# A change to a kernel

A Trainium2 kernel in raw Bass. Each change is traced through the code before it is run; then its result is given, and at the end why.

## The inputs

From the reference program:

~~~python
D_MODEL = 1024
BATCH = 1
SEQ = 256
DEPTH = 1
HEAD_DIM = 64
RMS_EPS = 1e-6
NEG_INF = -1e30
ATTN_SCALE = HEAD_DIM ** -0.5
POOL_WIDTH = 512
POOL_GROUPS = 4
POOL_GROUP_DIM = POOL_WIDTH // POOL_GROUPS
POOL_WINDOWS = (2, 4, 8, 16)
SWA_Q_HEADS = 8
SWA_KV_HEADS = 2
SWA_GROUP = SWA_Q_HEADS // SWA_KV_HEADS
SWA_WINDOW = 128
SWA_BLOCK = 128
SWA_WIDTH = SWA_Q_HEADS * HEAD_DIM
SWA_KV_WIDTH = SWA_KV_HEADS * HEAD_DIM
MOBA_HEADS = 8
MOBA_BLOCK = 256
MOBA_TOPK = 3
MOBA_Q_CHUNK = 64
MOBA_WIDTH = MOBA_HEADS * HEAD_DIM
N_BRANCH = 3
IN_SIZES = (POOL_WIDTH, POOL_WIDTH,
            SWA_WIDTH, SWA_KV_WIDTH, SWA_KV_WIDTH, SWA_WIDTH,
            MOBA_WIDTH, MOBA_WIDTH, MOBA_WIDTH, MOBA_WIDTH,
            N_BRANCH * D_MODEL)
IN_WIDTH = sum(IN_SIZES)
N_FOX_HEADS = 8
N_SB_HEADS = 8
FOX_WIDTH = N_FOX_HEADS * HEAD_DIM
SB_WIDTH = N_SB_HEADS * HEAD_DIM
N_GROUPS = 4
EXPERTS_PER_GROUP = 4
N_EXPERTS = N_GROUPS * EXPERTS_PER_GROUP
TOP_K_EXPERTS = 2
N_MOD = 6
def setup_inputs(seed=0):
    out = dict(first_inputs(seed))
    for name, value in second_inputs(seed + 1).items():
        if name != "x":
            out[name + "_2"] = value
    return out
def setup_inputs(seed=0):
    import zlib
    import numpy as np
    out = dict(_drawn_inputs(seed))
    spreads = {}
    factors = {'sink_logits': 8.0,
     'ada_b_2': 3.33,
     'norm1_g_2': 8.0,
     'b_forget_2': 8.0,
     'norm2_g_2': 5.529,
     'router_group_b_2': 8.0,
     'router_expert_b_2': 8.0,
     'final_g_2': 2.802}
    for name, (base, spread) in spreads.items():
        noise = np.random.default_rng([zlib.crc32(name.encode()), seed]).standard_normal(out[name].shape)
        drawn = base * np.exp(spread * noise) if base else spread * noise
        out[name] = jnp.asarray(drawn.astype(out[name].dtype))
    for name, factor in factors.items():
        out[name] = (out[name] * factor).astype(out[name].dtype)
    return out
~~~

## The kernel

This version passes the check below. Parts that the changes do not touch are left out, as marked.

~~~python
from contextlib import ExitStack
import numpy as np
import concourse.bass as bass
from concourse import mybir
F32 = mybir.dt.float32
F32R = mybir.dt.float32r
I32 = mybir.dt.int32
ALU = mybir.AluOpType
ACT = mybir.ActivationFunctionType
X = mybir.AxisListType.X
LN_EXP, SILU_SET = "natural_log_exp_and_others", "silu_and_others"
P = 128
T = 256
TT = T // P
D = 1024
KD = D // P
HD = 64
W512 = 512
EPS = 1e-6
NEG = -1e30
N_MOD = 6
# ... lines 22 to 25 left out
SLOTS = 64
PAIRS = N_EXPERTS // 2
WINDOWS = (2, 4, 8, 16)
CHUNK = KD * W512
# ... lines 30 to 36 stand in the diff
IN2 = dict(qa=0, ka=512, va=1024, fa=1536, qb=1544, kb=2056, vb=2568, gate=3080)
VEC = {}
_at = 0
for _name, _n in (("eps", 1), ("norm_g", 8), ("norm1_g", 8), ("norm2_g", 8), ("c", 8), ("pool_scale", 4),
                  ("ada_b", 48), ("b_forget", 1), ("sink", 8), ("router_b", 20)):
    VEC[_name] = slice(_at, _at + _n)
    _at += _n
N_VEC = _at
# ... lines 45 to 51 stand in the diff
N_CON = _at
def constants():
    c = np.zeros((P, N_CON), np.float32)
# ... lines 55 to 68 left out
def plan():
    steps = []
    unit = lambda *u: steps.append(("unit",) + u)
# ... lines 72 to 77 left out
    def heads(todo, n=1):
        for _ in range(n):
            h = todo.pop(0)
# ... lines 81 to 99 stand in the diff
    unit("hT", 0, 1, 0)
    unit("hT", 0, 1, 1)
    unit("tm", "cv", 0)
# ... lines 103 to 111 stand in the diff
    first, last = 0, 16
    todo = list(range(0, 18))
    seq = [(("fm", "bq", 0), 1), (("fm", "bq", 1), 1), (("bkv",), 1), (("mix", 0), 0), (("mix", 1), 0)]
    seq += [(("tm", f"g{i}", t), 2 if (i, t) in ((2, 0), (3, 0), (0, 0)) else 1) for i in (4, 5, 2, 3, 0, 1) for t in range(TT)]
    low_due = None
    for n, (u, entering) in enumerate(seq):
        unit_and_heads(u, entering)
        if low_due:
            steps.append(("y_split_low", low_due))
            low_due = None
        if n == 10:
            steps.append(("y_split", "c"))
            low_due = "c"
# ... lines 125 to 146 stand in the diff
        unit("wout", blk, 0, 0)
        unit("mT", blk, 1, 0)
        unit("mT", blk, 1, 1)
        steps.append(("norm_half", 2 * blk - 1, 0))
        unit("wout", blk, 0, 1)
    steps.append(("mods", 0))
# ... lines 153 to 173 stand in the diff
    unit("FT",)
    first, last = 16, 32
    todo = list(range(16, 34))
    seq = [(("fm", "qb", 1), 1), (("fm", "kb", 0), 1), (("fm", "kb", 1), 2), (("tm", "h0", 0), 1),
           (("tm", "h0", 1), 2), (("tm", "h1", 0), 1), (("tm", "h1", 1), 2), (("tm", "h2", 0), 1),
# ... lines 179 to 209 left out
    split = []
    for s in steps:
        split += [c for c in chunk_of(s) if c[0] != "ada" and c not in split]
    places, before = [], {}
# ... lines 214 to 229 left out
    steps = [x for i, s in enumerate(steps) for x in before.get(i, []) + [s]]
    assert [s[1:] for s in steps if s[0] == "split"] == [(c, q) for c in split for q in PIECES]
    assert [s[1:] for s in steps if s[0] == "split_low"] == [(c, q) for c in split for q in PIECES if q < POOL_FROM]
    chunks = []
    for s in steps:
        for name in chunk_of(s):
            if name not in chunks:
# ... lines 237 to 244 stand in the diff
        return [(step[2],)]
    if step[0] == "unit" and step[1] == "bkv":
        return [("bkv",)]
    if step[0] == "unit" and step[1] == "proj":
        return [("proj", step[2])]
# ... lines 250 to 252 left out
STEPS, CHUNKS = plan()
UNITS = [s[1:] for s in STEPS if s[0] == "unit"]
SILU = ("cz", "bz", "az")
def evictor(u):
    if u[0] in ("tm", "bkv", "fa", "FT") or (u[0] == "fm" and u[1] not in SILU) or (u[0:2] == ("hT", 2) and u[3] == 0):
        return "act"
    return "dve"
def evict_count(u):
# ... lines 261 to 271 stand in the diff
SILU_UNITS = [u for u in UNITS if u[0] == "fm" and u[1] in SILU]
SIGMOIDS = [s for s in STEPS if s[0] == "sigmoid"]
NORMS = [s[1:] for s in STEPS if s[0] == "norm"] + [(4, 0), (4, 1)]
HALF_NORMS = [s[1:] for s in STEPS if s[0] == "norm_half"]
XN_NORMS = [s for s in NORMS if s[0] in (0, 2, 3)]
def two_block_kernel(nc, a, out):
# ... lines 278 to 294 left out
        elif c[0] in IN2:
# ... lines 296 to 301 left out
    with ExitStack() as ctx:
        def sb(name, shape, dt=F32):
            return ctx.enter_context(nc.sbuf_tensor(name, shape, dt))
        def sem(name):
            return ctx.enter_context(nc.semaphore(name))
# ... lines 307 to 312 left out
        shared = dict(hT=[P, KD, T], work=[P, 6656], mixed=[P, 3, 4, T],
                      gates=[P, 24, T], fa_w=[P, KD, 8], fa_hi=[P, KD, 8])
        ring = [two_names(f"ring{i}", [P, CHUNK]) for i in range(RING + 2)]
        hT, work, mixed, gates, fa_w, fa_hi = (two_names(n, shape) for n, shape in shared.items())
# ... lines 317 to 329 stand in the diff
        stat = sb("stat", [P, 10, 9])
# ... lines 331 to 337 stand in the diff
        fox_neg_ident = sb("fox_neg_ident", [8, 8])
        foxT = sb("foxT", [P, TT, 8])
        n_rounds = sb("n_rounds", [P, 1], I32)
# ... lines 341 to 343 left out
        fox = sig[0:8, :, :].rearrange("p h n -> p (h n)").rearrange("p (r t) -> p r t", r=4)
# ... lines 345 to 372 left out
        cs = lambda name: con[:, CON[name]]
        ident, ones = cs("ident"), cs("ones")
# ... lines 375 to 381 stand in the diff
        fin1_loaded = sem("fin1_loaded")
        fin2_loaded = sem("fin2_loaded")
        chunk_loaded = [sem(f"chunk_loaded{s}") for s in range(RING + 2)]
        odd_loaded = [sem(f"odd_loaded{j}") for j in range(DOUBLED)]
        unit_done = sem("unit_done")
# ... lines 387 to 393 stand in the diff
        half_mean_ready = sem("half_mean_ready")
        ms_ready = sem("ms_ready")
# ... lines 396 to 447 left out
        def evicted(u):
            return (act_evicted if evictor(u) == "act" else dve_evicted), evict_count(u)
        def sigmoids(first_tile, block):
            return [n for n, g in enumerate(SIGMOIDS) if g[1] == first_tile][block - 1 if first_tile < 16 else 0] + 1
        def wait_chunk(eng, c):
            n = CHUNKS.index(c)
            eng.wait_ge(chunk_loaded[n % RING], 16 * (n // RING + 1))
            return ring[n % RING][:, :]
# ... lines 456 to 489 left out
                eng.wait_ge(pair_sem(j, odd), half * 16 + 16 * (dense_uses(slot_of(j)) + 1))
        @block.sync
# ... lines 492 to 499 stand in the diff
                wait_slot_free(n)
                src = chunk_source(c)
                dst = ring[n % RING][:, 0:src.shape[1] * src.shape[2]]
                sp.dma_start(dst.rearrange("p (k n) -> p k n", n=src.shape[2]), src)\
                  .then_inc(chunk_loaded[n % RING], 16)
            def load(it, pair, odd, j, first=False):
                name, e = PAIR_LOADS[j]
                if first and not odd and j < RING:
                    wait_slot_free(len(CHUNKS) + j)
                elif first and not odd:
                    assert slot_of(j) == RING + SPLITS.index(("wout", 2, 0)) % 2
                    sp.wait_ge(unit_done, UNITS.index(("wout", 2, 1, 0)) + 1)
                elif first and j == 3:
                    sp.wait_ge(xn_ready, len(XN_NORMS))
                elif first:
                    sp.wait_ge(unit_done, UNITS.index(("wout", 2, 1, 1)) + 1)
                elif j < DOUBLED:
                    sp.wait_ge(gu_done, it * 2 - 3 + j // 2)
                else:
                    sp.wait_ge(down_done, it * 2 - 1 + j - DOUBLED)
                w = a[name][0][bass.ds(pair * 2 + e, 1)].rearrange("e (k p) n -> p (e k) n", p=P)
                at = 0
                for i, part in enumerate(pair_parts(j, odd)):
                    n = part.shape[1]
                    if first and odd and j == 2 and i == 0:
                        sp.wait_ge(unit_done, UNITS.index(("logit", 1)) + 1)
                    if not (first and odd and j == 3 and i in EARLY_PARTS):
                        sp.dma_start(part, w[:, at:at + n]).then_inc(pair_sem(j, odd), 16)
                    at += n
            EARLY_PARTS = (1, 3, 4)
            def load_early(parts):
# ... lines 531 to 533 left out
                for i in parts:
                    at = sum(place.shape[1] for place in places[:i])
                    sp.dma_start(places[i], w[:, at:at + places[i].shape[1]]).then_inc(pair_sem(3, 1), 16)
# ... lines 537 to 540 left out
            def load_rest_of_round(r):
                def step(pair, odd, order):
# ... lines 543 to 552 left out
            sp.wait_ge(unit_done, UNITS.index(("mod", 2 * N_MOD - 1)) + 1)
            load_early(EARLY_PARTS[1:])
            load(0, 0, 0, 1, True)
            sp.wait_ge(scores_masked, 32)
# ... lines 557 to 560 left out
            sp.wait_ge(rounds_ready, 1)
# ... lines 562 to 567 left out
            for t in range(TT):
                for half in range(2):
                    cols = slice(half * W512, (half + 1) * W512)
                    sp.wait_ge(out_ready, 2 * t + half + 1)
                    sp.dma_start(out[0][t * P:(t + 1) * P, cols], x_res[:, t, cols]).then_inc(stored, 16)
            sp.wait_ge(stored, 16 * 2 * TT)
        @block.tensor
        def _(pe):
            def product(out, a, b, start, stop):
                nc.tensor.matmul(out, a[0], b[0], start=start, stop=False, skip_group_check=True)
                nc.tensor.matmul(out, a[0], b[1], start=False, stop=False, skip_group_check=True)
                return nc.tensor.matmul(out, a[1], b[0], start=False, stop=stop, skip_group_check=True)
            def x_parts(k, at, n):
                return as_rounded(hT[:, k, at:at + n]), as_rounded(hT_lo[:, k, at:at + n])
            def parts(c, width):
                hi, lo = (x.rearrange("p (k n) -> p k n", n=width)
# ... lines 584 to 590 stand in the diff
                    else:
                        pe.wait_ge(chunk_split_pool, (SPLIT - POOL_FROM) * m + q - POOL_FROM + 1)
            def unit(n, u, halves):
                b = unit_bank[n % 3]
                if n >= 3 and 0 in halves:
                    pe.wait_ge(*evicted(UNITS[n - 3]))
                kind = u[0]
                if kind == "hT":
                    _, norm, t, half = u
                    pe.wait_ge(xn_ready, XN_NORMS.index(((0, 2, 3)[norm], t)) + 1)
# ... lines 601 to 605 left out
                elif kind in ("fm", "tm", "bkv", "fa"):
                    block2 = kind == "fa" or u[1:2] and (u[1] in IN2 or u[1][0] == "h")
                    pe.wait_ge(*evicted(("hT", 1 if block2 else 0, u[2] if kind == "tm" else 1, 1)))
# ... lines 609 to 636 left out
                elif kind == "mix":
                    pe.wait_ge(pooled_ready, 1)
                    pe.wait_ge(small_loaded, 16 * 3)
                    for j in range(2):
                        g = 2 * u[1] + j
                        last = nc.tensor.matmul(b[:, j * T:(j + 1) * T], pw[:, g, :], pool_a[:, g, :],
# ... lines 643 to 656 stand in the diff
                    pe.wait_ge(y_split_done, Y_SPLITS.index(br) + 1)
                    for k in range(4):
                        wait_piece(n, ("proj", br), k)
                        y = [as_rounded(x[:, k, t * P:(t + 1) * P]) for x in (y_high[br], y_low[br])]
                        last = product(b, y, w(k, half * W512, W512), k == 0, k == 3)
                elif kind == "mT":
                    _, blk, t, half = u
                    pe.wait_ge(*evicted(("proj", "a" if blk == 1 else "s", t, half)))
# ... lines 665 to 667 left out
                elif kind == "wout":
                    _, blk, t, half = u
                    w = parts(("wout", blk, half), W512)
                    pe.wait_ge(*evicted(("mT", blk, t, 1)))
                    for k in range(KD):
                        wait_piece(n, ("wout", blk, half), k // 2)
# ... lines 674 to 680 left out
                elif kind == "logit":
                    t = u[1]
                    for k in range(KD):
                        if k % 4 == 0:
                            pe.wait_ge(*evicted(("hT", 2, t, k // 4)))
                        last = nc.tensor.matmul(b[:, 0:20], hT[:, k, t * P:(t + 1) * P], rt_w[:, k, :],
                                                start=k == 0, stop=k == KD - 1)
                elif kind == "rank":
                    pe.wait_ge(sel_ready, 1)
                    before = cs("before")
# ... lines 691 to 696 left out
                if 1 in halves:
                    last.then_inc(unit_done, 1)
# ... lines 699 to 711 left out
            def wait_operands(h):
                if h in (0, 8, 16, 24):
                    for u in ((("fm", "cq", 1), ("fm", "ck", 1)), (("fm", "bq", 1), ("bkv",)),
                              (("fm", "qa", 1), ("fm", "ka", 1), ("FT",)), (("fm", "qb", 1), ("fm", "kb", 1)))[h // 8]:
                        pe.wait_ge(*evicted(u))
            def scores(h):
# ... lines 718 to 721 left out
                q, k, _ = operands(h)
# ... lines 723 to 730 left out
                else:
                    nc.tensor.matmul(b[:, 0:T], k[:, 0:P], q[:, 0:T], start=True, stop=True)
                    last = nc.tensor.matmul(b[:, T:T + P], k[:, P:T], q[:, P:T], start=True, stop=True)
                last.then_inc(scores_done, 1)
            def turn(h):
                b = trans_bank[h % 2]
# ... lines 737 to 744 stand in the diff
                else:
                    nc.tensor.matmul(b[:, 0:384], cs("suffix"), soft[:, h % 2, :], start=True, stop=False,
                                     skip_group_check=True)
                    last = nc.tensor.matmul(b[:, P:T], ones[:, 0:P], soft[:, h % 2, T:T + P], start=False, stop=True,
                                            skip_group_check=True)
                last.then_inc(pt_done, 1)
            def values(h):
                if h in (0, 8, 16, 24):
                    pe.wait_ge(*evicted((("tm", "cv", 1), ("bkv",), ("tm", "va", 1), ("tm", "vb", 1))[h // 8]))
# ... lines 754 to 756 left out
                _, _, v = operands(h)
                o = o_bank[HD * (h % 2):HD * (h % 2) + HD, :]
                nc.tensor.matmul(o[:, 0:T], v[0], probT[:, h % 2, 0:T], start=True, stop=False,
                                 skip_group_check=True)
                nc.tensor.matmul(o[:, P:T], v[1], probT[:, h % 2, T:T + P], start=False, stop=True,
                                 skip_group_check=True).then_inc(o_done, 1)
            def residual(n):
                t, half = n // 2, n % 2
                nc.tensor.matmul(out_bank[n], ident, x_res[:, t, half * W512:(half + 1) * W512], start=True, stop=True,
                                 skip_group_check=True)
            rank_bank = (len(UNITS) - 1) % 3
            n, begun = 0, False
            for s in STEPS:
                if s == ("unit", "rank"):
                    pe.wait_ge(o_evicted, 16)
                    pe.wait_ge(act_evicted, evict_count([u for u in UNITS if evictor(u) == "act"][-1]))
                    pe.wait_ge(*evicted(("logit", 1)))
# ... lines 774 to 788 left out
            def scatter(t):
                for half in range(2):
                    last = nc.tensor.matmul(out_bank[2 * t + half], combT[:, t * P:(t + 1) * P],
                                            y_pair[:, half * W512:(half + 1) * W512], start=False, stop=True,
                                            skip_group_check=True)
# ... lines 794 to 803 left out
            pe.wait_ge(*evicted(("rank",)))
# ... lines 805 to 862 left out
        def _(act_e):
            links = [0]
            def link(ins):
                links[0] += 1
# ... lines 867 to 874 stand in the diff
                    act_e.dma_start(rt_w[:, :, :], a["router_w"].rearrange("(k p) n -> p k n", p=P)).then_inc(small_loaded, 16)
                act_e.dma_start(gate_rows[:, :, :], a["gate_b"]).then_inc(gate_rows_loaded, 16)
            act_e.dma_start(vec[:, :], a["vec"]).then_inc(vec_loaded, 16)
            act_e.dma_start(con[:, 0:P], a["con"][:, 0:P]).then_inc(ident_loaded, 16)
            nc.scalar.preload_act_table_set(LN_EXP)
            act_e.wait_ge(vec_loaded, 16)
            nc.scalar.activation(c_tmp[:, 0, :], vec[:, VEC["c"]], ACT.Exp, scale=-1.0).then_inc(c_exp, 1)
            def norm_half(n, t):
                if t == 0:
                    nc.scalar.preload_act_table_set(LN_EXP)
                act_e.wait_ge(*evicted(("wout", 1 if n == 1 else 2, t, 0)))
                nc.scalar.activation(junk[:, 0:W512], x_res[:, t, 0:W512], ACT.Square,
                                     accum_out=stat[:, NORMS.index((n, t)), 6:7]).then_inc(half_sumsq_ready, 1)
            def norm(n, t):
# ... lines 889 to 893 left out
                elif n in (1, 3):
                    act_e.wait_ge(*evicted(("wout", 1 if n == 1 else 2, t, 1)))
# ... lines 896 to 906 left out
                if (n, t) in HALF_NORMS:
                    act_e.wait_ge(half_mean_ready, HALF_NORMS.index((n, t)) + 1)
                link(nc.scalar.activation(s[:, 2:3], s[:, 0:1], ACT.Ln, scale=1.0 / D, bias=eps))
                nc.scalar.activation(s[:, 3:4], s[:, 2:3], ACT.Exp, scale=-0.5).then_inc(guess_ready, 1)
            def unit(n, u):
                b = unit_bank[n % 3]
                kind = u[0]
                if evictor(u) == "dve":
                    if kind == "fm":
                        i = SILU_UNITS.index(u)
                        if i >= 2:
                            act_e.wait_ge(*evicted(SILU_UNITS[i - 2]))
                        act_e.wait_ge(unit_done, n + 1)
                        nc.scalar.activation(sig[:, i % 2, :], b, ACT.Sigmoid).then_inc(sig_ready, 1)
                    if u in HI_UNITS:
                        t, half = u[2:]
                        act_e.wait_ge(unit_done, n + 1)
# ... lines 924 to 939 left out
                act_e.wait_ge(unit_done, n + 1)
# ... lines 941 to 965 left out
            def probs(h):
# ... lines 967 to 975 left out
                else:
# ... lines 977 to 980 left out
                    else:
                        act_e.wait_ge(unit_done, UNITS.index(("proj", "a", 1, 1)) + 1)
# ... lines 983 to 985 left out
            def turned(h):
# ... lines 987 to 995 left out
            def sigmoid(first_tile):
                block = 2 if first_tile < 16 and gates_made[0] >= 3 else 1
                units = [u for u in UNITS if u[0] == "tm" and u[1] in [f"{'gh'[block - 1]}{first_tile // 4 + i}" for i in range(2)]]
# ... lines 999 to 1003 left out
                    nc.scalar.preload_act_table_set(LN_EXP)
            gates_made = [0]
# ... lines 1006 to 1012 stand in the diff
                if br == "a":
# ... lines 1014 to 1022 stand in the diff
                    act_e.dma_start(fin_g, a["fin1"]).then_inc(fin1_loaded, 16)
                else:
                    act_e.wait_ge(scores_done, 24)
                    act_e.wait_ge(scores_masked, 24)
                    act_e.dma_start(fin_g, a["fin2"]).then_inc(fin2_loaded, 16)
            def fa_split():
                act_e.wait_ge(small_loaded, 16 * 3)
                nc.scalar.activation(as_rounded(fa_hi[:, :, :]), fa_w[:, :, :], ACT.Copy).then_inc(fa_hi_ready, 1)
            def logf():
# ... lines 1032 to 1034 left out
                nc.scalar.activation(fox[:, 1, :], fox[:, 2, :], ACT.Ln, bias=1.0).then_inc(fox_log, 1)
            n = 0
            for s in STEPS:
                if s[0] == "unit":
                    unit(n, s[1:])
                    n += 1
                elif s[0] == "norm":
# ... lines 1042 to 1049 stand in the diff
                    turned(s[1])
                elif s[0] == "logf":
                    logf()
# ... lines 1053 to 1079 left out
        def _(pool_e):
            for s in STEPS:
                if s[0] == "split" and s[2] >= POOL_FROM:
                    _, c, q = s
                    pool_e.wait_ge(chunk_hi, SPLIT * SPLITS.index(c) + PIECES.index(q) + 1)
# ... lines 1085 to 1088 left out
        def _(dve):
            v = nc.vector
            links = [0]
            def link(ins):
                links[0] += 1
                ins.then_inc(dve_chain, 1)
                dve.wait_ge(dve_chain, links[0])
# ... lines 1096 to 1102 stand in the diff
            def norm_half(n, t):
                s = stat[:, NORMS.index((n, t)), :]
                dve.wait_ge(half_sumsq_ready, HALF_NORMS.index((n, t)) + 1)
                v.tensor_scalar(s[:, 8:9], s[:, 6:7], 1.0 / D, EPS, ALU.mult, ALU.add).then_inc(half_mean_ready, 1)
            def norm(n, t):
# ... lines 1108 to 1111 left out
                if (n, t) in HALF_NORMS:
                    dve.wait_ge(half_mean_ready, HALF_NORMS.index((n, t)) + 1)
                    eps = s[:, 8:9]
                v.tensor_scalar(s[:, 1:2], s[:, 0:1], 1.0 / D, eps, ALU.mult, ALU.add).then_inc(ms_ready, 1)
# ... lines 1116 to 1122 left out
                if n in (1, 4):
                    dve.wait_ge(fin1_loaded if n == 1 else fin2_loaded, 16)
                    x = x_res[:, t, :] if n == 1 else psum[:, 2 * t:2 * t + 2, :].rearrange("p h n -> p (h n)")
                    for half in range(2):
                        cols = slice(half * W512, (half + 1) * W512)
                        v.scalar_tensor_tensor(x_res[:, t, cols], x[:, cols], rstd, fin_g[:, cols], ALU.mult, ALU.mult)\
                         .then_inc(x1_ready if n == 1 else out_ready, 1)
                else:
                    if n == 2:
                        dve.wait_ge(x1_ready, 2 * t + 2)
                    v.tensor_scalar(xn[:, t, :], x_res[:, t, :], rstd, None, ALU.mult).then_inc(xn_ready, 1)
            def unit(n, u):
# ... lines 1135 to 1137 left out
                kind = u[0]
                flat = lambda ap: ap.rearrange("p n t -> p (n t)")
                if kind == "fm":
# ... lines 1141 to 1143 left out
                    v.tensor_tensor(flat(z), b, sig[:, i % 2, :], ALU.mult).then_inc(dve_evicted, 1)
                    return
                dve.wait_ge(unit_done, n + 1)
                if u in HI_UNITS:
                    dve.wait_ge(hi_ready, HI_UNITS.index(u) + 1)
                if kind == "hT":
                    _, norm_i, t, half = u
# ... lines 1151 to 1170 left out
                elif kind == "mT":
                    _, blk, t, half = u
# ... lines 1173 to 1176 left out
                elif kind == "mix":
                    dve.wait_ge(*evicted(("fm", "az", 1)))
                    for j in range(2):
                        g = 2 * u[1] + j
# ... lines 1181 to 1186 stand in the diff
                        dve.wait_ge(gate_rows_loaded, 16)
                        row = gate_rows[:, c // 2 == 5, (c % 2) * W512:(c % 2 + 1) * W512]
                        last = v.tensor_tensor(row, b[:, :], row, ALU.add)
                    else:
                        bias = vec[:, VEC["ada_b"]][:, 4 * c:4 * c + 4]
                        last = v.tensor_tensor(mod[:, c, :], b[:, 0:4], bias, ALU.add)
                elif kind == "proj":
                    _, br, t, half = u
# ... lines 1195 to 1202 left out
                elif kind == "wout":
                    _, blk, t, half = u
# ... lines 1205 to 1227 left out
            def pool():
                dve.wait_ge(*evicted(("fm", "ax", 1)))
# ... lines 1230 to 1235 left out
                inv = cs("inv_count").rearrange("p (g t) -> p g t", g=4)
                for g, w in enumerate(WINDOWS):
                    s = (pool_a, pool_b)[g % 2][:, g, :]
                    link(v.tensor_tensor(s[:, 0:16], s[:, 0:16], inv[:, g, :], ALU.mult))
                    v.tensor_tensor(pool_a[:, g, 0:16], s[:, 0:16], pool_x[:, g, 0:16], ALU.subtract)
# ... lines 1241 to 1260 stand in the diff
                v.tensor_tensor(as_rounded(w[:, piece]), w[:, piece], was_rounded(high(c)[:, piece]), ALU.subtract)\
                 .then_inc(chunk_split, 1)
            def y_split_low(br):
                dve.wait_ge(y_hi, Y_SPLITS.index(br) + 1)
                v.tensor_tensor(as_rounded(y_low[br]), y_low[br], was_rounded(y_high[br]), ALU.subtract).then_inc(y_split_done, 1)
            def fa_split():
                dve.wait_ge(fa_hi_ready, 1)
                v.tensor_tensor(as_rounded(fa_w[:, :, :]), fa_w[:, :, :], was_rounded(fa_hi[:, :, :]), ALU.subtract).then_inc(fa_split_done, 1)
            def mods(i):
                c = (2, 8)[i]
                dve.wait_ge(*evicted(("mod", c + 1)))
                g = vec[:, VEC["norm1_g" if i == 0 else "norm2_g"]]
                v.scalar_tensor_tensor(aff[:, i, :], mod[:, c:c + 2, :].rearrange("p c j -> p (c j)"), 1.0, g,
                                       ALU.add, ALU.mult).then_inc(mods_ready, 1)
            def probs(h):
                s = score[:, h % 2, :]
                st = hstat[:, h % 2, :]
# ... lines 1278 to 1286 stand in the diff
                    else:
                        dve.wait_ge(pt_evicted, h - 1)
                mask = cs("mask_causal" if h < 8 or 16 <= h < 24 else "mask_swa" if h < 16 else "mask_strict")
                if 16 <= h < 24:
                    v.scalar_tensor_tensor(s[:, 0:P], b[:, 0:P], foxT[:, 0, h - 16:h - 15], mask[:, 0:P], ALU.add, ALU.add)
                    v.scalar_tensor_tensor(s[:, P:384], b[:, P:384], foxT[:, 1, h - 16:h - 15], mask[:, P:384], ALU.add, ALU.add)\
                     .then_inc(scores_masked, 1)
                else:
                    v.tensor_tensor(s, b[:, 0:384], mask, ALU.add).then_inc(scores_masked, 1)
                dve.wait_ge(scores_masked, h + 1)
                if h < 24:
                    ins = v.tensor_reduce(st[:, 0:1], s[:, 0:P], X, ALU.max, negate=True)
                    ins = v.tensor_reduce(st[:, 1:2], s[:, P:384], X, ALU.max, negate=True)
                    if 8 <= h < 16:
                        link(ins)
                        link(v.tensor_scalar(st[:, 8:9], vec[:, VEC["sink"]][:, h - 8:h - 7], -1.0, None, ALU.mult))
                        ins = v.tensor_scalar(st[:, 0:2], st[:, 0:2], st[:, 8:9], None, ALU.min)
                    ins.then_inc(max_ready, 1)
# ... lines 1305 to 1309 left out
                    v.tensor_scalar(s[:, P:384], s[:, P:384], st[:, 7:8], None, ALU.mult).then_inc(probs_ready, 1)
                else:
                    dve.wait_ge(exp_done, h + 1)
                    z = soft[:, h % 2, :]
                    v.scalar_tensor_tensor(z, s, 0.0, z, ALU.max, ALU.add).then_inc(probs_ready, 1)
            def turned(h):
# ... lines 1316 to 1319 left out
            def outputs(h):
# ... lines 1321 to 1325 left out
                if h < 16:
                    if h in (1, 9):
                        dve.wait_ge(*evicted(("fm", "cz" if h == 1 else "bz", 1)))
                    v.tensor_tensor(y, o_bank[:, 0:T], y, ALU.mult).then_inc(o_evicted, 1)
                else:
                    v.tensor_copy(y, o_bank[:, 0:T]).then_inc(o_evicted, 1)
# ... lines 1332 to 1338 stand in the diff
                own = logits.unsqueeze(3).to_broadcast([P, n, 4, 4])
                more = rt[:, scratch:scratch + 16 * n].rearrange("p (n i j) -> p n i j", n=n, i=4)
                same = rt[:, scratch + 16 * n:scratch + 32 * n].rearrange("p (n i j) -> p n i j", n=n, i=4)
                tie = cs("tie").rearrange("p (i j) -> p i j", i=4).unsqueeze(1).to_broadcast([P, n, 4, 4])
# ... lines 1343 to 1347 left out
            def route():
                v.memset(y_pair, 0.0).then_inc(y_ready, 2)
                v.memset(combT, 0.0).then_inc(combT_evicted, 1)
                dve.wait_ge(*evicted(("logit", 1)))
# ... lines 1352 to 1367 left out
                v.tensor_tensor(sel, two, top.unsqueeze(2).to_broadcast([P, 8, 4]), ALU.mult).then_inc(sel_ready, 1)
# ... lines 1369 to 1384 left out
            def slots():
                dve.wait_ge(*evicted(("rank",)))
                v.tensor_tensor(onehot, iota, columns(pos, 0), ALU.is_equal).then_inc(onehot_ready, 1)
# ... lines 1388 to 1392 left out
                v.tensor_scalar(n_rounds[:, :], r[:, 3:4], 1.0, None, ALU.add).then_inc(rounds_ready, 1)
            pos = rt[:, 300:336].rearrange("p (t e) -> p t e", t=TT)
            comb = rt[:, 1000:1036].rearrange("p (t e) -> p t e", t=TT)
            iota = cs("iota").unsqueeze(1).unsqueeze(1).to_broadcast([P, TT, 2, SLOTS])
            def columns(ap, pair):
                return ap[:, :, bass.ds(pair * 2, 2)].unsqueeze(3).to_broadcast([P, TT, 2, SLOTS])
            n = 0
            for s in STEPS:
# ... lines 1401 to 1408 stand in the diff
                for k in range(4, KD):
                    last = v.tensor_scalar(xg[:, k, :], x_bank[1][:, (k - 4) * P:(k - 3) * P], aff[:, 1, k:k + 1],
                                           mod[:, 7, k - 4:k - 3], ALU.mult, ALU.add)
# ... lines 1412 to 1415 left out
            with dve.Fori(0, rounds) as r:
                with dve.Fori(0, PAIRS) as pair:
                    it = r * PAIRS + pair
                    dve.wait_ge(onehot_ready, it + 1)
                    v.tensor_tensor(combine, onehot, columns(comb, pair), ALU.mult).then_inc(combine_ready, 1)
                    dve.wait_ge(gather_done, it * 2 + 2)
                    dve.wait_ge(combine_ready, it + 1)
                    v.tensor_tensor(onehot, iota, columns(pos, pair + 1), ALU.is_equal).then_inc(onehot_ready, 1)
# ... lines 1424 to 1429 left out
                    v.tensor_copy(combT, gu_bank[0][:, 0:T]).then_inc(combT_evicted, 1)
# ... lines 1431 to 1443 left out
def kernel(**inputs):
# ... lines 1445 to 1452 left out
    vec = np.concatenate([np.full((P, 1), EPS, np.float32), columns(inp["norm_g"]), columns(inp["norm1_g_2"]), columns(inp["norm2_g_2"]),
# ... lines 1454 to 1472 left out
~~~

## The check

Each version is built for the chip and then run in the instruction-level simulator with its race detector on. The run must end, and the outputs must be finite and agree with the reference within bounds. A version can fail by a data race, a semaphore race, a deadlock, NaN or inf, wrong values, a read of memory that it has not written, or a refusal by the build. The simulator fills memory that was never written with NaN and refuses most reads of bytes that still belong to an earlier tile.

## Change 1, to the kernel above

~~~diff
--- before.py
+++ after.py
@@ -30,7 +30,6 @@
 RING = 5
 DOUBLED = 4
 SPLIT = 4
-ADA_PARTS = 4
 POOL_FROM = 1
 PIECES = (1, 0, 2, 3)
 IN1 = dict(ax=0, az=512, bq=1024, bkv=1536, bz=1792, cq=2304, ck=2816, cv=3328, cz=3840, gate=4352)
@@ -45,7 +44,7 @@
 CON = {}
 _at = 0
 for _name, _n in (("ident", 128), ("mask_causal", 384), ("mask_swa", 384), ("mask_strict", 384),
-                  ("suffix", 128), ("before", 128), ("ones", 256), ("iota", 64), ("inv_count", 64),
+                  ("suffix", 128), ("before", 128), ("ones", 128), ("iota", 64), ("inv_count", 64),
                   ("tie", 16)):
     CON[_name] = slice(_at, _at + _n)
     _at += _n
@@ -81,19 +80,14 @@
             for kind, g in (("S", h), ("T", h - 1), ("V", h - 2)):
                 if first <= g < last:
                     steps.append((kind, g))
-    ada = [(c, part) for c in range(2 * N_MOD) for part in range(ADA_PARTS)]
+    ada = list(range(2 * N_MOD))
     ada_due = []
-    def some_ada(n):
-        for _ in range(n):
-            if ada:
-                c, part = ada.pop(0)
-                if ada_due and part == ADA_PARTS // 2:
-                    unit("mod", ada_due.pop(0))
-                steps.append(("ada", c, part))
-                if part == ADA_PARTS - 1:
-                    ada_due.append(c)
-            elif ada_due:
-                unit("mod", ada_due.pop(0))
+    def some_ada():
+        if ada_due:
+            unit("mod", ada_due.pop(0))
+        if ada:
+            ada_due.append(ada.pop(0))
+            unit("ada", ada_due[-1])
     steps += [("norm", 0, 0), ("norm", 0, 1)]
     unit("hT", 0, 0, 0)
     unit("hT", 0, 0, 1)
@@ -103,9 +97,9 @@
     unit("tm", "cv", 1)
     for name in ("cz", "bz", "az", "ax", "cq", "ck"):
         unit("fm", name, 0)
-        some_ada(2 * (name != "cz"))
         unit("fm", name, 1)
-        some_ada(2 * (name != "cz"))
+        if name != "cz":
+            some_ada()
         if name == "ax":
             steps.append(("pool",))
     steps.append(("load_final_g", 0))
@@ -125,22 +119,22 @@
         if n == 11:
             steps.append(("y_split", "a"))
             low_due = "a"
-        if n < 5 and n != 2 or entering == 1 and u[0] == "tm" and u != ("tm", "g2", 1):
-            some_ada(1)
     assert not todo
     steps += [("sigmoid", 16), ("y_split", "b"), ("fa_split",), ("y_split_low", "b")]
     for br in "cb":
         for t in range(TT):
             for half in range(2):
                 unit("proj", br, t, half)
-                if half:
-                    some_ada(1)
+                if (t, half) == (1, 1):
+                    some_ada()
                 if (t, half) == (0, 1):
                     steps.append(("sigmoid", 8 if br == "c" else 0))
     def merge_and_out(br, blk):
         unit("proj", br, 0, 0)
         unit("proj", br, 0, 1)
         unit("proj", br, 1, 0)
+        if blk == 1:
+            some_ada()
         unit("mT", blk, 0, 0)
         unit("mT", blk, 0, 1)
         unit("proj", br, 1, 1)
@@ -153,21 +147,23 @@
     merge_and_out("a", 1)
     steps += [("norm", 1, 0), ("norm", 2, 0)]
     unit("wout", 1, 1, 0)
+    some_ada()
     unit("hT", 1, 0, 0)
     unit("hT", 1, 0, 1)
     steps.append(("norm_half", 1, 1))
     unit("wout", 1, 1, 1)
     steps += [("norm", 1, 1), ("norm", 2, 1)]
+    some_ada()
+    some_ada()
     unit("tm", "va", 0)
     unit("hT", 1, 1, 0)
     unit("hT", 1, 1, 1)
     for u in (("tm", "vb", 0), ("tm", "va", 1), ("tm", "vb", 1), ("fm", "qa", 0), ("fm", "qa", 1),
               ("fm", "ka", 0), ("fm", "ka", 1)):
         unit(*u)
-        some_ada(2)
-    while ada or ada_due:
-        some_ada(1)
-    steps.append(("load_late",))
+        if u == ("tm", "vb", 1) or u == ("fm", "qa", 0):
+            some_ada()
+    assert not ada and not ada_due
     unit("fa",)
     steps.append(("logf",))
     unit("fm", "qb", 0)
@@ -237,8 +233,8 @@
                 chunks.append(name)
     return steps, chunks
 def chunk_of(step):
-    if step[0] == "ada":
-        return [("ada", step[1])]
+    if step[0] == "unit" and step[1] == "ada":
+        return [("ada", step[2])]
     if step[0] == "split":
         return [step[1]]
     if step[0] in ("unit", "begin") and step[1] in ("fm", "tm"):
@@ -261,11 +257,8 @@
     n = UNITS.index(u)
     return sum(evictor(v) == evictor(u) for v in UNITS[:n + 1])
 def last_reader(chunk, first=False):
-    if chunk[0] == "ada":
-        order = [s[1] for s in STEPS if s[0] == "ada" and s[2] == ADA_PARTS - 1]
-        return "dve", order.index(chunk[1]) + 1
     n = [i for i, u in enumerate(UNITS) if chunk in chunk_of(("unit",) + u)][0 if first else -1]
-    return "pe", n + 1
+    return n + 1
 SPLITS = [s[1] for s in STEPS if s[0] == "split" and s[2] == PIECES[0]]
 Y_SPLITS = [s[1] for s in STEPS if s[0] == "y_split"]
 HI_UNITS = [u for u in UNITS if u[0] == "mT" or u[0] == "hT" and u[1] < 2]
@@ -317,13 +310,11 @@
         as_rounded = lambda ap: bass.AP(rounded[ap.tensor.name], ap.offset, ap.ap)
         was_rounded = lambda ap: as_rounded(ap).bitcast(F32)
         con = sb("con", [P, N_CON])
-        late = slice(CON["mask_strict"].start, CON["suffix"].stop)
         vec = sb("vec", [P, N_VEC])
         gate_rows = sb("gate_rows", [P, 2, D])
         x_res = sb("x_res", [P, TT, D])
         sig = sb("sig", [P, 2, W512])
         ada_acc = sb("ada_acc", [P, W512])
-        ada_accs = ada_acc[:, :], con[:, late]
         attn = sb("attn", [P, 4, 384])
         score = attn[:, 0:2, :]
         probT = attn[:, 2:4, :]
@@ -331,7 +322,7 @@
         hstat = sb("hstat", [P, 2, 12])
         mod = sb("mod", [P, 2 * N_MOD, 4])
         aff = sb("aff", [P, 2, KD])
-        c_act = sb("c_act", [P, KD])
+        c_wide = sb("c_wide", [P, KD, 32])
         c_tmp = sb("c_tmp", [P, 2, KD])
         pw = sb("pw", [P, 4, P])
         rt_w = sb("rt_w", [P, KD, 20])
@@ -375,7 +366,6 @@
         x_loaded = [sem(f"x_loaded{t}") for t in range(TT)]
         ident_loaded = sem("ident_loaded")
         con_loaded = sem("con_loaded")
-        late_loaded = sem("late_loaded")
         gate_rows_loaded = sem("gate_rows_loaded")
         vec_loaded = sem("vec_loaded")
         small_loaded = sem("small_loaded")
@@ -387,7 +377,7 @@
         act_evicted = sem("act_evicted")
         dve_evicted = sem("dve_evicted")
         sig_ready = sem("sig_ready")
-        ada_done = sem("ada_done")
+        c_ready = sem("c_ready")
         c_exp = sem("c_exp")
         sumsq_ready = sem("sumsq_ready")
         half_sumsq_ready = sem("half_sumsq_ready")
@@ -492,8 +482,7 @@
         def _(sp):
             def wait_slot_free(n):
                 if n >= RING:
-                    who, count = last_reader(CHUNKS[n - RING])
-                    sp.wait_ge(ada_done if who == "dve" else unit_done, count)
+                    sp.wait_ge(unit_done, last_reader(CHUNKS[n - RING]))
             for t in range(TT):
                 sp.dma_start(x_res[:, t, :], x_in[t * P:(t + 1) * P, :]).then_inc(x_loaded[t], 16)
             for n, c in enumerate(CHUNKS):
@@ -584,7 +573,7 @@
                           for x in (high(c), ring[CHUNKS.index(c) % RING][:, :]))
                 return lambda k, at, n: (as_rounded(hi[:, k, at:at + n]), as_rounded(lo[:, k, at:at + n]))
             def wait_piece(n, c, q):
-                if last_reader(c, first=True)[1] == n + 1:
+                if last_reader(c, first=True) == n + 1:
                     m = SPLITS.index(c)
                     if q < POOL_FROM:
                         pe.wait_ge(chunk_split, POOL_FROM * m + q + 1)
@@ -643,14 +632,22 @@
                                                 start=True, stop=True)
                 elif kind == "mod":
                     c = u[1]
-                    pe.wait_ge(con_loaded, 16 * 2)
-                    pe.wait_ge(ada_done, c + 1)
+                    pe.wait_ge(con_loaded, 16)
+                    pe.wait_ge(*evicted(("ada", c)))
                     if c // 2 in (2, 5):
-                        last = nc.tensor.matmul(b[:, :], ones[:, 0:P], ada_accs[c % 2], start=True, stop=True)
+                        last = nc.tensor.matmul(b[:, :], ones[:, 0:P], ada_acc[:, :], start=True, stop=True)
                     else:
                         for j in range(4):
-                            last = nc.tensor.matmul(b[:, j:j + 1], ada_accs[c % 2][:, j * P:(j + 1) * P], ones[:, 0:1],
+                            last = nc.tensor.matmul(b[:, j:j + 1], ada_acc[:, j * P:(j + 1) * P], ones[:, 0:1],
                                                     start=True, stop=True)
+                elif kind == "ada":
+                    w = wait_chunk(pe, u).rearrange("p (k n) -> p k n", n=W512)
+                    if u[1] == 0:
+                        pe.wait_ge(c_ready, 1)
+                    for k in range(KD):
+                        j = k % 4
+                        last = nc.tensor.matmul(b[32 * j:32 * j + 32, :], c_wide[:, k, :], w[:, k, :],
+                                                start=k < 4, stop=k >= 4, skip_group_check=True)
                 elif kind == "proj":
                     _, br, t, half = u
                     w = parts(("proj", br), D)
@@ -737,8 +734,6 @@
                 if h >= 2:
                     pe.wait_ge(pt_evicted, h - 1)
                 pe.wait_ge(probs_ready, h + 1)
-                if h == 24:
-                    pe.wait_ge(late_loaded, 16)
                 if h < 24:
                     for j in range(3):
                         last = nc.tensor.transpose(b[:, j * P:(j + 1) * P], score[:, h % 2, j * P:(j + 1) * P], ident)
@@ -867,8 +862,7 @@
                 ins.then_inc(act_chain, 1)
                 act_e.wait_ge(act_chain, links[0])
             def load_rest():
-                for cols in (slice(P, late.start), slice(late.stop, N_CON)):
-                    act_e.dma_start(con[:, cols], a["con"][:, cols]).then_inc(con_loaded, 16)
+                act_e.dma_start(con[:, P:N_CON], a["con"][:, P:N_CON]).then_inc(con_loaded, 16)
                 with nc.allow_non_contiguous_dma(reason="few bytes"):
                     act_e.dma_start(pw[:, :, :], a["pool_w"][0].rearrange("g c d -> c g d")).then_inc(small_loaded, 16)
                     act_e.dma_start(fa_w[:, :, :], k_rows(w_in2, slice(IN2["fa"], IN2["fa"] + 8))).then_inc(small_loaded, 16)
@@ -1006,7 +1000,7 @@
             def split(c, q):
                 m, src = SPLITS.index(c), wait_chunk(act_e, c)
                 if m >= 2 and q == PIECES[0]:
-                    act_e.wait_ge(unit_done, last_reader(SPLITS[m - 2])[1])
+                    act_e.wait_ge(unit_done, last_reader(SPLITS[m - 2]))
                 piece = piece_of(c, q)
                 nc.scalar.activation(as_rounded(high(c)[:, piece]), src[:, piece], ACT.Copy).then_inc(chunk_hi, 1)
             def y_split(br):
@@ -1014,9 +1008,6 @@
                     act_e.wait_ge(*evicted(("mix", 1)))
                 act_e.wait_ge(o_evicted, dict(a=4, c=4, b=8, f=12, s=16)[br])
                 nc.scalar.activation(as_rounded(y_high[br]), y_low[br], ACT.Copy).then_inc(y_hi, 1)
-            def load_late():
-                act_e.wait_ge(unit_done, UNITS.index(("mod", 2 * N_MOD - 1)) + 1)
-                act_e.dma_start(con[:, late], a["con"][:, late]).then_inc(late_loaded, 16)
             def load_final_g(i):
                 if i == 0:
                     act_e.wait_ge(*evicted(SILU_UNITS[-1]))
@@ -1042,8 +1033,8 @@
                     norm(s[1], s[2])
                     if s[1:] == (0, 1):
                         load_rest()
-                elif s[0] in ("norm_half", "sigmoid", "split", "y_split", "fa_split", "load_final_g", "load_late"):
-                    dict(norm_half=norm_half, load_final_g=load_final_g, load_late=load_late, sigmoid=sigmoid, split=split, y_split=y_split, fa_split=fa_split)[s[0]](*s[1:])
+                elif s[0] in ("norm_half", "sigmoid", "split", "y_split", "fa_split", "load_final_g"):
+                    dict(norm_half=norm_half, load_final_g=load_final_g, sigmoid=sigmoid, split=split, y_split=y_split, fa_split=fa_split)[s[0]](*s[1:])
                 elif s[0] == "S":
                     probs(s[1])
                 elif s[0] == "T":
@@ -1096,7 +1087,8 @@
             dve.wait_ge(c_exp, 1)
             link(v.tensor_scalar(c_tmp[:, 1, :], c_tmp[:, 0, :], 1.0, None, ALU.add))
             link(v.reciprocal(c_tmp[:, 0, :], c_tmp[:, 1, :]))
-            link(v.tensor_tensor(c_act[:, :], c_tmp[:, 0, :], vec[:, VEC["c"]], ALU.mult))
+            link(v.memset(c_wide[:, :, :], 0.0))
+            v.tensor_tensor(c_wide[:, :, 0], c_tmp[:, 0, :], vec[:, VEC["c"]], ALU.mult).then_inc(c_ready, 1)
             dve.wait_ge(ident_loaded, 16)
             v.tensor_scalar(fox_neg_ident[:, :], ident[0:8, 0:8], -1.0, None, ALU.mult)
             norms_on_xn = [0]
@@ -1181,6 +1173,10 @@
                         y = mixed[:, 2, g, :]
                         last = v.scalar_tensor_tensor(y, b[:, j * T:(j + 1) * T], vec[:, VEC["pool_scale"]][:, g:g + 1],
                                                       y, ALU.mult, ALU.mult)
+                elif kind == "ada":
+                    if u[1] >= 1:
+                        dve.wait_ge(unit_done, UNITS.index(("mod", u[1] - 1)) + 1)
+                    last = v.tensor_copy(ada_acc[:, :], b)
                 elif kind == "mod":
                     c = u[1]
                     if c // 2 in (2, 5):
@@ -1241,20 +1237,6 @@
                     last = v.scalar_tensor_tensor(pool_a[:, g, 16:T], s[:, 16:T], 1.0 / w, pool_x[:, g, 16:T],
                                                   ALU.mult, ALU.subtract)
                 last.then_inc(pooled_ready, 1)
-            def ada(c, part):
-                w = wait_chunk(dve, ("ada", c)).rearrange("p (k n) -> p k n", n=W512)
-                acc, n = ada_accs[c % 2], KD // ADA_PARTS
-                if c >= 2 and part == 0:
-                    dve.wait_ge(unit_done, UNITS.index(("mod", c - 2)) + 1)
-                for k in range(n * part, n * part + n):
-                    if k == 0:
-                        ins = v.tensor_scalar(acc, w[:, 0, :], c_act[:, 0:1], None, ALU.mult)
-                    else:
-                        ins = v.scalar_tensor_tensor(acc, w[:, k, :], c_act[:, k:k + 1], acc, ALU.mult, ALU.add)
-                    if k < KD - 1:
-                        link(ins)
-                    else:
-                        ins.then_inc(ada_done, 1)
             def split_low(c, q):
                 dve.wait_ge(chunk_hi, SPLIT * SPLITS.index(c) + PIECES.index(q) + 1)
                 w, piece = ring[CHUNKS.index(c) % RING][:, :], piece_of(c, q)
@@ -1278,9 +1260,7 @@
                 b = score_bank[h % 2]
                 dve.wait_ge(scores_done, h + 1)
                 if h == 0:
-                    dve.wait_ge(con_loaded, 16 * 2)
-                if h == 24:
-                    dve.wait_ge(late_loaded, 16)
+                    dve.wait_ge(con_loaded, 16)
                 if h >= 2:
                     if h - 2 < 24:
                         dve.wait_ge(pt_done, h - 1)
@@ -1332,7 +1312,7 @@
             def logf():
                 dve.wait_ge(fox_log, 1)
                 link(v.scalar_tensor_tensor(fox[:, 3, :], fox[:, 0, :], 0.0, fox[:, 1, :], ALU.min, ALU.subtract))
-                v.tensor_tensor_scan(fox[:, 2, :], ones[0:8, 0:T], fox[:, 3, :], 0.0, ALU.mult, ALU.add)\
+                v.tensor_tensor_scan(fox[:, 2, :], ones[0:8, 0:1].to_broadcast([8, T]), fox[:, 3, :], 0.0, ALU.mult, ALU.add)\
                  .then_inc(fox_ready, 1)
             def ranks(dst, logits, n, scratch):
                 other = logits.unsqueeze(2).to_broadcast([P, n, 4, 4])
@@ -1401,8 +1381,8 @@
                 if s[0] == "unit":
                     unit(n, s[1:])
                     n += 1
-                elif s[0] not in ("begin", "split", "y_split", "sigmoid", "load_final_g", "load_late"):
-                    dict(norm_half=norm_half, split_low=split_low, y_split_low=y_split_low, fa_split=fa_split, norm=norm, ada=ada, S=probs, T=turned, V=outputs, pool=pool, mods=mods, logf=logf,
+                elif s[0] not in ("begin", "split", "y_split", "sigmoid", "load_final_g"):
+                    dict(norm_half=norm_half, split_low=split_low, y_split_low=y_split_low, fa_split=fa_split, norm=norm, S=probs, T=turned, V=outputs, pool=pool, mods=mods, logf=logf,
                          route=route, slots=slots)[s[0]](*s[1:])
             def xg_half(it):
                 dve.wait_ge(gather_done, it * 2 + 2)
~~~

### Trace

**Step 1, the hunks in order.**
- `ADA_PARTS` goes; `ones` shrinks from 256 to 128 columns.
- `some_ada` now emits units `("mod", c-1)` and `("ada", c)`; call sites are moved, and the `load_late` step is removed.
- `chunk_of` and `last_reader` treat ada chunks as read by a PE unit.
- `ada_accs`, `late` and `c_act` go; `c_wide [P, 8, 32]` is added. `late_loaded` and `ada_done` go; `c_ready` comes.
- SP waits only on `unit_done`; `wait_piece` and `split` take the plain integer.
- PE: `mod` reads `ada_acc`; a new `ada` unit writes four 32-partition strips of `unit_bank[n % 3]`; the h == 24 wait goes.
- ACT: one DMA for `con[:, P:N_CON]`; `load_late` goes.
- DVE: builds `c_wide`, copies the bank to `ada_acc`, drops `ada` and the h == 24 wait, waits `con_loaded` at 16, scans with a broadcast of `ones`.

**Step 2, does `assert not ada and not ada_due` hold?** Twelve chunks need 13 calls: call 1 gives ada 0, call k gives mod k-2 and ada k-1, call 13 gives mod 11. Calls: bz, az, ax, cq, ck make 5; proj c and b at (1,1) make 7; `merge_and_out` with blk 1 makes 8; after wout 1 1 0, 9; the pair after the norms, 11; vb 1 and qa 0, 13. The count is exact.

**Step 3, are mod values ready for their readers?** `mods(0)` waits for evicted ("mod", 3), which is emitted by call 5 after ck, before the `("mods", 0)` step. mod 0 and 1 are earlier. mod 9 comes with call 11, before va 0; in the old plan it needed the 43rd part, inside the closing loop of seven units. No `mods(1)` placement that worked before can now be too early. Rows 4, 5, 10 and 11 are complete before qa 1.

**Step 4, arithmetic of the ada unit.** `c_wide[:, k, :]` is [128, 32] with only column 0 nonzero, and `w[:, k, :]` is [128, 512]. The output strip is 32 x 512 fp32, one bank. k = 0 writes partitions 0-31, k = 3 writes 96-127, k = 4 returns to 0-31, and k = 7 ends at 96-127. Row 32j holds the k = j and k = j+4 sum; other rows are 0. All 128 partitions are written, so the copy reads nothing stale. `mod` sums over 128 partitions with `ones`, either as the replicated row or as one column per j. The total is the full product.

**Step 5, does `start` for j = 1 erase strip 0?** Four groups are open in one bank. The Trainium skill on PSUM says the zero region is the bank times the 32-partition quadrants written, and that groups in different quadrants are independent. Each strip is exactly one quadrant, so k = 4 accumulates onto k = 0. Start partitions 0, 32, 64 and 96 are all legal column tiles by the TensorE page. K is 128, so no second row tile touches the bank.

**Step 6, `c_wide` initialisation.** `link(v.memset(...))` waits for the zero fill before the column-0 multiply, whose operands are each [P, 8] and whose reciprocal input was linked. That multiply raises `c_ready`; PE waits `c_ready` ≥ 1 at ada 0 and later ada units follow in program order.

**Step 7, `ada_acc` with one buffer.** For c = 0 there is no prior reader. For c = 1, DVE waits unit_done of mod 0, emitted just before ada 1. For c = 11 it waits mod 10. PE mod c waits `evicted(("ada", c))`. Is there a cycle? mod c-1 needs ada c-1's eviction, which lies earlier in DVE order and does not need ada c. No cycle. The eviction increment is on a left-out line shared with `mod`, which also assigns `last`.

**Step 8, banks.** PE unit n waits for the evictor of UNITS[n-3], and ada falls to "dve" in `evictor`. Twelve units are added, so `rank_bank = (len(UNITS) - 1) % 3` is unchanged and the tail's bank choice stays.

**Step 9, ring of 5.** `("ada", c)` resolves through `chunk_of` and `last_reader`. All non-ada chunks are split, and split m waits for the reader of m-2, so two are live at most. The dense place is around wout 1 1: after it come ada 8 and possibly va before `wout 1 1 1`; ada 9, ada 10 and vb come later. Five further chunks are never needed before wout 1 1 1. For va, the fifth successor is qa or ada 11, after tm va 1. Split placement lines are left out, so their result under the new step list is not visible.

**Step 10, removed waits.** `con_loaded` now has one DMA and the printed waits want 16, so none can hang. The strict mask and suffix are no longer overwritten by the ada accumulator; DVE's h == 0 wait covers the mask, and PE's mod wait covers the suffix. Who orders `inv_count` in `pool`? PE mod 0 waits `con_loaded`, and DVE evicts mod 0 (call 2) before pool, behind `unit_done`. That closes it. A `con_loaded` wait on a left-out line cannot be checked.

SP's `mod 11` wait before `load_early` is met sooner, but the whole chunk loop precedes it, and that loop waited for the reader of the sixth-last chunk, in late block 2.

**Step 11, `ones`.** The printed uses are 0:P and 0:1. The scan reads `ones[0:8, 0:1]` broadcast to [8, 256], a zero-step input of the right length; a source may repeat. DVE has passed `con_loaded` by then.

**Step 12, space.** Bytes per partition before: ring 7 x 16384 = 114688, hT 8192, work 26624, mixed 12288, gates 24576, fa pair 512, giving 186880. Then con 7744, vec 456, gate_rows 8192, x_res 8192, sig 4096, ada_acc 2048, attn 6144, stat 360, hstat 96, mod 192, aff 64, c_act 32, c_tmp 64, pw 2048, rt_w 640, fox 32 + 64, n_rounds 4, giving 40468. The printed total is 227348. The change is -512 for ones, +1024 for c_wide and -32 for c_act: +480, to 227828. Active size is 229376, leaving 1548 less alignment and whatever is reserved. The old total already exceeds 208 KiB, so the full 16 KiB of scratch is not being subtracted from this kernel. Left-out lines could still hold small tensors, so this is a residual risk.

**Step 13, weighing.** No printed line yields a fault. The riskiest access is the four-strip accumulation in one bank, closed by the quadrant-wise zero region and the matching 32-wide strips. Residual doubts are the 480 bytes and the unseen split placement. The expectation is a pass.

Verdict before the run: it passes the check (chance of passing: 80 in 100).

### Result

The version passed the check. It also gave the right result on a Trainium2 chip.

## Why change 1 passed

A near version deadlocked:

~~~text
DeadlockException: Deadlock detected!
simulate(): machine quiescent with 49 timeline(s) still parked — deadlock:
  core 0 I-125: parked on SemWait { wait: SyncWait { sync_type: semaphore, id: 120, ant_name: Some("unit_done"), wait_mode: sem_ge_imm, wait_value: Some(83), wait_reg: None }, receive_overhead_ns: 0 }
  core 0 I-2583: parked on SemWait { wait: SyncWait { sync_type: semaphore, id: 110, ant_name: Some("chunk_loaded1"), wait_mode: sem_ge_imm, wait_value: Some(112), wait_reg: None }, receive_overhead_ns: 29 }
[cut]
~~~

From that version to this one:

~~~diff
--- before.py
+++ after.py
@@ -126,4 +126,6 @@
             for half in range(2):
                 unit("proj", br, t, half)
+                if (t, half) == (1, 1):
+                    some_ada()
                 if (t, half) == (0, 1):
                     steps.append(("sigmoid", 8 if br == "c" else 0))
@@ -155,5 +157,4 @@
     some_ada()
     unit("tm", "va", 0)
-    some_ada()
     unit("hT", 1, 1, 0)
     unit("hT", 1, 1, 1)
@@ -161,5 +162,5 @@
               ("fm", "ka", 0), ("fm", "ka", 1)):
         unit(*u)
-        if u[0] == "tm" or not u[2]:
+        if u == ("tm", "vb", 1) or u == ("fm", "qa", 0):
             some_ada()
     assert not ada and not ada_due
~~~

The easiest place to break is the five-slot ring. Chunk n waits `sp.wait_ge(unit_done, last_reader(CHUNKS[n - RING]))`, and SP loads in `CHUNKS` order. `va` holds its slot from its load until `("tm", "va", 1)`.

In the near version, counting units puts `("tm", "va", 1)` 83rd, which is the parked `unit_done` value. `chunk_loaded1` at 112 means chunk 31, and 31 - 5 = 26. Twenty projection and output chunks plus ada 0 to 5 precede it, so chunk 26 is `va`. The chunks loaded after `va` and needed before its second unit include ada 6, 7, 8, 9 and `vb`: five, with ada 10 as a sixth. Chunk 31 thus waits for a unit that stands behind its own reader. The parked reader is likely the PE at ada 9; the message does not name the engine.

The passing version calls `some_ada()` after `if (t, half) == (1, 1):` in the proj loop, twice in all, drops the call after `unit("tm", "va", 0)`, and keeps only `if u == ("tm", "vb", 1) or u == ("fm", "qa", 0):` later. If `va` is again loaded just before the ada that follows `wout 1 1 0`, only ada 8, 9, 10 and `vb` lie between. The rule comes from the code.

The trace in hindsight. The forecast was right. Step 9 decided it: "For va, the fifth successor is qa or ada 11, after tm va 1". That is the boundary the near version crossed, though the step called `wout 1 1` "the dense place" and gave `va` one sentence without listing the four chunks between. Recounted: 13 calls, the 43rd part, twelve added units, 227348 and 227828 bytes, 1548 below the active size. Step 9 rested on left-out split placement, step 12 on unseen tensors, step 7 on an unseen eviction increment, and step 10 on possible unseen `con_loaded` waits. The simulator pass settles the order and the space for the build; the correct chip result supports the four-strip accumulation of step 5 there too.

To carry over. When loads are moved within one in-order ring of R slots, list for each chunk the later chunks that must be read before its last reader: R or more is a deadlock, and a chunk with two separated readers is the one to count first.
